# A change to a kernel

A Trainium2 kernel in Tile for eight cores. Each change is traced through the code before it is run; then its result is given, and at the end why.

## The inputs

From the reference program:

~~~python
D_MODEL = 1024
BATCH = 1
SEQ = 512
DEPTH = 2
GRID_W = 64
CTX_LEN = 256
N_MIXERS = 2
N_RWKV = (DEPTH + 1) // 2
N_GLA = DEPTH // 2
NORM_EPS = 1e-6
RWKV_HEAD = 64
RWKV_HEADS = D_MODEL // RWKV_HEAD
DECAY_LORA = 64
ICLR_LORA = 64
GATE_LORA = 128
RWKV_GN_EPS = 64e-5
GLA_HEADS = 4
GLA_QK = D_MODEL // 2
GLA_DK = GLA_QK // GLA_HEADS
GLA_DV = D_MODEL // GLA_HEADS
GLA_GATE_RANK = 16
GLA_GATE_NORM = 16.0
GLA_CHUNK = 64
GLA_CONV_CH = 2 * GLA_QK + D_MODEL
GLA_IN = GLA_CONV_CH + D_MODEL + 2 * GLA_GATE_RANK
CONV_K = 3
PEER_HEADS = 8
N_KEYS = 128
N_EXPERTS = N_KEYS * N_KEYS
PEER_QDIM = 256
PEER_TOPK = 16
PEER_BLOCK = 128
kernel_name = "hybrid_rwkv7_gla_peer_dit"
~~~

## The kernel

This version passes the check below. Parts that the changes do not touch are left out, as marked.

~~~python
import concourse.bass as bass
import concourse.tile as tile
from concourse import mybir
F = mybir.dt
ACT = mybir.ActivationFunctionType
ALU = mybir.AluOpType
AX = mybir.AxisListType
GRP = [list(range(8))]
ALL8 = ("core_a", "core_b", "hbm")
KB = 1024
def input_shard_spec():
    return {
        "ada_w": (None, None, ALL8),
        "ada_b": (None, ALL8),
        "rw_w1": (None, None, ALL8, None),
        "rw_a1": (None, None, ALL8, None),
        "rw_g1": (None, ALL8, None),
        "rw_w2": (None, None, None, ALL8),
        "rw_a2": (None, None, None, ALL8),
        "rw_g2": (None, None, ALL8),
        "rw_w0": (None, None, ALL8),
        "rw_a0": (None, None, ALL8),
# ... lines 23 to 32 left out
class K:
    def __init__(self, tc, ins, outs, big, per, psp):
        self.tc, self.nc, self.ins, self.outs = tc, tc.nc, ins, outs
        self.big, self.per, self.psp = big, per, psp
        self.n = 0
        self.cc = 0
    def b(self, name, shape, dt, off):
        self.n += 1
        return self.big.tile(shape, dt, name=f"{name}_{self.n}", offset=int(off * KB))
    def p(self, name, shape, dt):
        self.n += 1
        return self.per.tile(shape, dt, name=f"{name}_{self.n}")
    def hold(self, off, kb, dep, eng):
        t = self.b("hold", [128, int(kb * 256)], F.float32, off)
        (eng.copy if eng is self.nc.scalar else eng.tensor_copy)(t[0:1, 0:1], dep)
    def ps(self, shape, dt=F.float32):
        self.n += 1
        return self.psp.tile(shape, dt, name=f"ps_{self.n}", tag="ps")
    def dump(self, name, ap, shape, dt):
        if DBG:
            d = self.nc.dram_tensor(name, shape, dt)
            self.nc.sync.dma_start(d.ap() if hasattr(d, "ap") and callable(d.ap) else d[tuple(slice(None) for _ in shape)], ap)
    def gather(self, dst, src, pat):
        tc = self.tc
        with tc.collective(replica_groups=GRP, shared_outs=[dst], sems=1) as cc:
            inc = cc.remote_dma_broadcast_einops(dst, src, remote_sem=cc.sems[0], repeat=pat)
            cc.wait_inc(cc.sems[0], inc, acquire=[dst])
    def a2a(self, dst, src, pat):
        tc = self.tc
        with tc.collective(replica_groups=GRP, shared_outs=[dst], sems=1) as cc:
            inc = cc.remote_dma_broadcast_einops(dst, src, remote_sem=cc.sems[0], rearrange=pat)
            cc.wait_inc(cc.sems[0], inc, acquire=[dst])
    def rsqrt(self, y, x, t, iters=2):
        v = self.nc.vector
        v.tensor_scalar(t.bitcast(F.int32), x.bitcast(F.int32), 1, None, ALU.arith_shift_right)
        v.tensor_scalar(y.bitcast(F.int32), t.bitcast(F.int32), -1, 0x5F3759DF, ALU.mult, ALU.add)
        for _ in range(iters):
            v.scalar_tensor_tensor(t, x, -0.5, y, ALU.mult, ALU.mult)
            v.tensor_tensor(t, t, y, ALU.mult)
            v.scalar_tensor_tensor(y, t, 1.5, y, ALU.add, ALU.mult)
    def ars(self, y, x, scale, eps):
        self.nc.scalar.activation(y, x, ACT.Abs_reciprocal_sqrt, bias=self.eps[eps][:] if eps else 0.0, scale=scale)
    def table(self, f, dep=None):
        if dep is None:
            self.nc.scalar.activation(self.warm[:, 1:2], self.warm[:, 0:1], f)
        else:
            self.nc.scalar.activation(self.warm[:, 1:2], dep, f, scale=0.0, bias=self.warm[:, 0:1])
    def gate_turns(self, dep):
        g = self.nc.gpsimd
        t = self.p("idg", [128, 128], F.bfloat16)
        g.tensor_copy(t[0:1, 0:1], dep)
        g.tensor_copy(t[:], self.idb[:])
        self.idu = t
    def rstd_cols(self, x, n, off, sc, act=True):
        nc = self.nc
        ps = self.ps([128, n])
# ... lines 89 to 112 left out
        self.ones_r = self.p("ones_r", [128, 128], F.float32r)
        v.tensor_scalar(self.ones_r[:], idf[:], 0.0, 1.0, ALU.mult, ALU.add)
        self.ones_b = self.p("ones_b", [128, 128], F.bfloat16)
# ... lines 116 to 124 left out
    def flags(self):
        nc, v = self.nc, self.nc.vector
        f = self.p("flags", [128, 9], F.float32)
        v.memset(f[:], 1.0)
        v.memset(f[:, 0:1], 0.0)
        v.memset(f[:, 8:9], 0.0)
        pv = v.partition_id()
        self.fl = self.p("fl", [128, 2], F.float32)
        v.tensor_copy(self.fl[:, 0:1], f[:, bass.ds(pv, 1)])
        v.tensor_copy(self.fl[:, 1:2], f[:, bass.ds(pv + 1, 1)])
    def vectors(self):
        nc, I = self.nc, self.ins
        e = nc.sync
        rows = lambda ap: ap.rearrange("(k p) -> k p", p=128)
        self.Wa = self.b("vrows_a", [32, 128], F.bfloat16, 172)
        e.dma_start(self.Wa[0:8, :], rows(I["c"][0]))
        e.dma_start(self.Wa[8:16, :], rows(I["c_ctx"][:]))
        self.Ma = self.b("mrows_a", [12, 128], F.bfloat16, 173)
        e.dma_start(self.Ma[:], I["ada_b"][:, :].rearrange("l (j p) -> (l j) p", p=128))
        e.dma_start(self.Wa[16:32, :], I["norm_mix"][:, :].rearrange("l (k p) -> (l k) p", p=128))
    def vectors_mix(self):
        self.Wb = self.b("vrows_b", [72, 128], F.bfloat16, 172.5)
        self.nc.sync.dma_start(self.Wb[24:72, :], self.ins["rw_mix"][0].rearrange("j (k p) -> (j k) p", p=128))
    def vectors_late(self):
        nc, I = self.nc, self.ins
        e = nc.sync
        e.dma_start(self.Wb[0:16, :], I["norm_ffn"][:, :].rearrange("l (k p) -> (l k) p", p=128))
        e.dma_start(self.Wb[16:24, :], I["final_norm"][:].rearrange("(k p) -> k p", p=128))
        M = self.Mb = self.b("mrows_b", [9, 128], F.bfloat16, 173.5)
        for r, nm in ((0, "rw_k_k"), (1, "rw_k_a"), (3, "rw_ln_w"), (4, "rw_ln_b")):
            e.dma_start(M[r:r + 1, :], I[nm][:, :])
        e.dma_start(M[2:3, :], I["rw_r_k"][:, :, :].rearrange("a h k -> a (h k)"))
        e.dma_start(M[5:7, :], I["rw_w0"][0])
        e.dma_start(M[7:9, :], I["rw_a0"][0])
    def turn_rows(self, dst, src, n):
        pt = self.ps([128, 128], F.bfloat16)
        self.nc.tensor.transpose(pt[:, 0:n], src[:], self.idb[0:n, 0:n])
        self.nc.vector.tensor_copy(dst, pt[:, 0:n])
    def vectors2(self):
        nc = self.nc
        self.vt = self.p("vt", [128, 104], F.float32)
        self.mt = self.p("mt", [128, 21], F.float32)
        self.turn_rows(self.vt[:, 0:32], self.Wa, 32)
        th = self.p("th", [128, 16], F.float32)
        nc.scalar.activation(th[:], self.vt[:, 0:16], ACT.Tanh, scale=0.5)
        nc.vector.tensor_scalar(th[:], th[:], 0.5, 0.5, ALU.mult, ALU.add)
        self.sc = self.p("sc", [128, 8, 2], F.float16)
        nc.vector.tensor_tensor(self.sc[:].rearrange("p k s -> p s k"), th[:].rearrange("p (s k) -> p s k", s=2),
                                self.vt[:, 0:16].rearrange("p (s k) -> p s k", s=2), ALU.mult)
        self.turn_rows(self.mt[:, 9:21], self.Ma, 12)
    def vectors3(self):
        self.turn_rows(self.vt[:, 32:104], self.Wb, 72)
        self.turn_rows(self.mt[:, 0:9], self.Mb, 9)
        self.mur = self.b("mur", [128, 48, 96], F.float16, 166)
        for j in (1, 4, 5, 2, 0, 3):
            self.nc.scalar.copy(self.mur[:, 8 * j:8 * j + 8, :], self.vt[:, 56 + 8 * j:64 + 8 * j].unsqueeze(2).to_broadcast([128, 8, 96]))
    def ada_load(self, l, off):
        aw = self.b("adaw", [128, 8, 768], F.bfloat16, off)
        for h in range(4):
            self.nc.sync.dma_start(aw[:, 2 * h:2 * h + 2], self.ins["ada_w"][l, 256 * h:256 * h + 256].rearrange("(k p) e -> p k e", p=128))
        return aw
    def ada_mul(self, l, aw):
        nc = self.nc
        ps = self.ps([128, 12])
# ... lines 189 to 204 left out
    def modAB(self, l, kind, gcol):
        nc = self.nc
        A = self.p("modA", [128, 8, 2], F.float32)
        m = self.mod[l]
        nc.vector.scalar_tensor_tensor(A[:], m[:, 8 * kind + 8:8 * kind + 16, :], 1.0,
                                       self.vt[:, gcol:gcol + 8].unsqueeze(2).to_broadcast([128, 8, 2]), ALU.add, ALU.mult)
        return A, m[:, 8 * kind:8 * kind + 8, :]
# ... lines 212 to 219 left out
        pg = g.partition_id()
# ... lines 221 to 224 left out
    def stage_in(self):
        nc, v = self.nc, self.nc.vector
        ps = self.ps([128, 8, 128], F.bfloat16)
        for k in range(8):
            nc.tensor.transpose(ps[:, k, 0:100], self.xr[:, k * 128:k * 128 + 128], self.idb[0:100, 0:100])
        xP = self.xP = self.b("xP", [128, 8, 100], F.float32, 32)
        v.tensor_copy(xP[:], ps[:, :, 0:100])
    def stage_in2(self):
        nc, v, xP = self.nc, self.nc.vector, self.xP
        xT = self.xT = self.p("xT", [128, 8, 96], F.float32)
        rs = self.rstd_cols(xP[:], 100, 36, 40, False)
        nc.scalar.copy(xT[:, :, 0:64], xP[:, :, 1:65])
        nc.scalar.copy(xT[:, :, 64:96], xP[:, :, 67:99])
        xn = self.b("xn", [128, 8, 100], F.float32, 42)
        v.tensor_tensor(xn[:], xP[:], rs[:].unsqueeze(1).to_broadcast([128, 8, 100]), ALU.mult)
        self.xn = xn
    def w_rkv(self, j, wts, hs=(0, 1)):
        ws = wts.setdefault(j, [])
        for h in hs:
            w = self.b(f"wrkv{j}{h}", [128, 4, 1024], F.bfloat16, 64 + 16 * j + 8 * h)
            self.nc.sync.dma_start(w[:], self.ins["rw_w_rkv"][0, j, 512 * h:512 * h + 512].rearrange("(k p) e -> p k e", p=128))
            ws.append(w)
    def project0(self, wts):
        nc, v = self.nc, self.nc.vector
        A, B = self.modAB(0, 0, 16)
        xn = self.xn
        hP = self.b("hP", [128, 8, 100], F.float32, 46)
        for s, (lo, hi) in enumerate(((0, 66), (66, 100))):
# ... lines 253 to 274 left out
        ps = self.ps([128, 3, 96])
# ... lines 276 to 289 left out
        def proj(q, j):
            for half in range(2):
                ps = self.ps([128, 4, 96])
                for s in range(4):
                    S = 4 * half + s
                    for k in range(8):
                        nc.tensor.matmul(ps[:, s, :], lhsT=wts[q][k // 4][:, k % 4, S * 128:S * 128 + 128], rhs=xj[j][:, k, :], start=k == 0, stop=k == 7)
                nc.scalar.copy(src[:, 4 * half:4 * half + 4, q, :], ps[:])
# ... lines 298 to 339 left out
    def rwkv_consts(self):
        nc, v, g = self.nc, self.nc.vector, self.nc.gpsimd
        self.rst = self.b("rst", [128, 768], F.float32, 21.5)
        g.memset(self.rst[:], 1.0)
        g.memset(self.rst[:].rearrange("p (a b) -> p a b", a=6)[:, :, 0:1], 0.0)
# ... lines 345 to 362 left out
    def rwkv_zero(self, starts):
        g = self.nc.gpsimd
        if 0 not in starts:
            self.MKLB = self.b("MKLB", [128, 24, 512], F.float16, 127)
        for n in starts:
            m = self.MKLB[:, n:n + 5:2, :] if n < 18 else self.MKLB[:, n:n + 3, :]
            g.memset(m.bitcast(F.int32), 0)
            g.tensor_copy(m[:, :, 256:384], self.idh[:].unsqueeze(1).to_broadcast([128, 3, 128]))
    def mask_pool(self, d, dst, ps, off):
        t = self.b("pwt", [128, 4, 128], F.float32, off)
        self.nc.scalar.copy(t[:].rearrange("p a b -> p (a b)"), ps[:])
        o = dst.rearrange("p (q e t) -> p e q t", e=2, t=128)
        t = t[:].rearrange("p (q e) t -> p e q t", e=2)
        sg = 1 if d == 0 else -1
        for e, op in enumerate((ALU.is_gt, ALU.is_ge)):
            self.nc.gpsimd.affine_select(o[:, e], t[:, e], [[0, 2], [sg, 128]], op, 0.0, base=0, channel_multiplier=-sg)
        self.nc.gpsimd.affine_select(o[:, 0, 1], o[:, 0, 1], [[-1, 128]], ALU.not_equal, 1.0, base=0, channel_multiplier=1)
    def rwkv_zero2(self):
        self.ABD = self.b("ABD", [128, 12, 128], F.float16, 157)
        self.SBD = self.b("SBD", [128, 12, 128], F.float16, 160)
        for t in (self.ABD, self.SBD):
            self.nc.gpsimd.memset(t[:].rearrange("p a b -> p (a b)").bitcast(F.int32), 0)
    def decay_mul(self):
# ... lines 386 to 397 left out
        for d in range(2):
            B_ = base[d]
# ... lines 400 to 409 left out
    def decays(self, ta):
# ... lines 411 to 415 left out
        AA, C, E1s, E2s, E3s, ES, EC, DG, KD = self.dec = [[] for _ in range(9)]
        for d in range(2):
            B_ = base[d]
# ... lines 419 to 451 left out
    def rwkv(self):
# ... lines 453 to 458 left out
        def seq(x, q):
            return x[:, :, q, 64:96], x[:, :, q, 0:64]
        def both(t):
            return t[:, 0:256].rearrange("p (r t) -> p r t", r=8), t[:, 256:768].rearrange("p (r t) -> p r t", r=8)
        base, (AA, C, E1s, E2s, E3s, ES, EC, DG, KD) = self.base, self.dec
        R, Kt, V = (self.b(nm, [128, 768], F.float16, 166 + 1.5 * q) for q, nm in enumerate("rkv"))
        for dst, src in zip(both(V), seq(rkv, 2)):
            s.copy(dst, src)
        QK, KI, BI = [], [], []
# ... lines 468 to 472 left out
        KZ, BZ = [[None, None], [None, None]], [[None, None], [None, None]]
        def pad_k(d):
            for h in range(2):
                t = KZ[d][h] = self.b(f"KZ{d}{h}", [128, 6, 128], F.float32r, ((95, 98), (178, 9))[d][h])
                s.activation(t[:], KI[d][:].bitcast(F.float32), ACT.Copy, scale=self.bd[:, h:h + 1])
        def pad_b(d):
            for h in range(2):
                t = BZ[d][h] = self.b(f"BZ{d}{h}", [128, 6, 128], F.float32r, ((6, 92), (175, 12))[d][h])
                v.scalar_tensor_tensor(t[:], r3(AA[d]), self.bd[:, h:h + 1], r3(kk), ALU.mult, ALU.mult)
# ... lines 482 to 530 left out
        KV = self.b("KV", [128, 24, 128], F.float16, 112)
        MKLB = self.MKLB
        T = self.b("T", [128, 24, 128], F.float16, 80)
        TT = self.b("TT", [128, 24, 128], F.float16, 86)
        X = self.b("X", [128, 24, 128], F.float16, 92)
        tm = [[self.b(f"tm{d}{q}", [128, 6, 128], F.float16, 121 + 3 * d + 1.5 * (q - 1)) for q in (1, 2)] for d in range(2)]
        def tm_part(d, q, w):
            src = (QK, KI, BI)[q][d]
            ps = self.ps([128, 3, 128])
            for i in range(3):
                lhs = src[:, 3 * w + i, 0, :] if q == 0 else src[:, 3 * w + i, :]
                nc.tensor.matmul(ps[:, i, :], lhsT=lhs, rhs=DG[d][:, 3 * w + i, :], start=True, stop=True)
            if q:
                s.copy(tm[d][q - 1][:, 3 * w:3 * w + 3, :], ps[:])
            else:
                for h in range(2):
                    a0 = 12 * d + 6 * h + 3 * w
                    s.copy(KV[:, a0:a0 + 3, 0:64], ps[:, :, 64 * h:64 * h + 64])
        def t_start(w):
            d, sl = w // 2, slice(6 * w, 6 * w + 6)
            v.tensor_tensor(TT[:, sl, :], MKLB[:, sl, 256:384], bc(self.lvl[1 - d][:, 0, :], 6), ALU.mult)
            pt = self.ps([128, 6, 128], F.float16)
            for i in range(6):
                nc.tensor.transpose(pt[:, i, :], TT[:, 6 * w + i, :], self.idh[:])
            s.copy(T[:, sl, :], pt[:])
# ... lines 556 to 579 left out
        wg = self.b("wg", [128, 6, 128], F.float32, 104)
# ... lines 581 to 613 left out
        def stage_a(j, b):
            px = self.ps([128, 4, 128])
            for i in range(4):
                nc.tensor.matmul(px[:, i, :], lhsT=MKLB[:, 4 * b + i, 256:384], rhs=T[:, 4 * b + i, :], start=True, stop=True)
            v.tensor_tensor(X[:, 4 * b:4 * b + 4, :], px[:], bc(self.lvl[b // 3][:, j, :], 4), ALU.mult)
        def stage_b(j, b):
            if j < 6:
                p1 = self.ps([128, 4, 128])
                for i in range(4):
                    nc.tensor.matmul(p1[:, i, :], lhsT=TT[:, 4 * b + i, :], rhs=X[:, 4 * b + i, :], start=True, stop=True)
            p2 = self.ps([128, 4, 128])
            for i in range(4):
                nc.tensor.matmul(p2[:, i, :], lhsT=X[:, 4 * b + i, :], rhs=TT[:, 4 * b + i, :], start=True, stop=True)
            if j < 6:
                (v.tensor_copy if b % 3 == 0 else s.copy)(T[:, 4 * b:4 * b + 4, :], p1[:])
            s.copy(TT[:, 4 * b:4 * b + 4, :], p2[:])
# ... lines 630 to 636 left out
        NUW = self.b("NUW", [128, 24, 128], F.float16, 98)
# ... lines 638 to 645 left out
        BC = self.b("BC", [128, 12, 64], F.float32, 80)
        QT = self.b("QT", [128, 12, 128], F.float16, 83)
        for d in range(2):
# ... lines 649 to 656 left out
            for i in range(6):
                for h in range(2):
                    n = d * 12 + h * 6 + i
                    o = ps[64 * h:64 * h + 64, i, :]
                    nc.tensor.matmul(o, lhsT=tm[d][0][:, i, 64 * h:64 * h + 64], rhs=Vt[:, i, 64 * h:64 * h + 64], start=True, stop=False)
                    nc.tensor.matmul(o, lhsT=tm[d][1][:, i, 64 * h:64 * h + 64], rhs=NUW[:, n, 64:128], start=False, stop=True)
            s.copy(BC[:, 6 * d:6 * d + 6, :], ps[:])
        order = [[0, 1, 2, 3, 4, 5], [1, 0, 5, 4, 3, 2]]
        pY = [self.ps([128, 3, 128]) for _ in range(2)]
        for i in range(6):
            for h in range(2):
                o = pY[i // 3][:, i % 3, 64 * h:64 * h + 64]
                for d in range(2):
                    n = d * 12 + h * 6 + i
                    nc.tensor.matmul(o, lhsT=MKLB[:, n, 128:256], rhs=Vt[:, i, 64 * h:64 * h + 64], start=i % 3 + h + d == 0, stop=False, skip_group_check=True)
                    nc.tensor.matmul(o, lhsT=MKLB[:, n, 384:512], rhs=NUW[:, n, 64:128], start=False, stop=False, skip_group_check=True)
        S = self.b("S", [128, 12, 64], F.float32, 175)
        S16 = self.b("S16", [128, 12, 64], F.float16, 178)
        def q_t(d, q):
            ps = self.ps([128, 3, 128])
            for i in range(3):
                nc.tensor.matmul(ps[:, i, :], lhsT=self.idh[:], rhs=Rd[d][:, 3 * q + i, :], start=True, stop=False, skip_group_check=True)
                for h in range(2):
                    n = d * 12 + h * 6 + 3 * q + i
                    nc.tensor.matmul(ps[64 * h:64 * h + 64, i, :], lhsT=NUW[:, n, 0:64], rhs=MKLB[:, n, 384:512], start=False, stop=True, skip_group_check=True)
            s.copy(QT[:, 6 * d + 3 * q:6 * d + 3 * q + 3, :], ps[:])
        for step in range(5):
            for d in range(2):
                a_, b_ = 6 * d + order[d][step], 6 * d + order[d][step + 1]
                if step == 0:
                    v.tensor_copy(S[:, b_, :], BC[:, a_, :])
                else:
                    ps = self.ps([128, 64])
                    nc.tensor.matmul(ps[:], lhsT=self.ABD[:, a_, :], rhs=S16[:, a_, :], start=True, stop=True)
                    v.scalar_tensor_tensor(S[:, b_, :], S[:, a_, :], EC[d][:, a_ - 6 * d:a_ - 6 * d + 1], BC[:, a_, :], ALU.mult, ALU.add)
                    v.tensor_tensor(S[:, b_, :], S[:, b_, :], ps[:], ALU.add)
                v.tensor_copy(S16[:, b_, :], S[:, b_, :])
                for h in range(2):
                    s.copy(self.SBD[64 * h:64 * h + 64, b_, 64 * h:64 * h + 64], S[64 * h:64 * h + 64, b_, :])
            if step < 4:
                q_t(step // 2, step % 2)
        Y = self.b("Y", [128, 6, 128], F.float32, 92)
# ... lines 699 to 705 left out
        for q in range(2):
            sl = slice(3 * q, 3 * q + 3)
            for i in range(3 * q, 3 * q + 3):
                ds = [d for d in range(2) if order[d][0] != i]
                for d in ds:
                    nc.tensor.matmul(pY[q][:, i % 3, :], lhsT=QT[:, 6 * d + i, :], rhs=self.SBD[:, 6 * d + i, :], start=False, stop=d == ds[-1], skip_group_check=True)
            s.copy(Y[:, sl, :], pY[q][:])
            v.tensor_reduce(st[:, 0, 6 * q:6 * q + 6], hv(Y, q), AX.X, ALU.add)
            v.scalar_tensor_tensor(hv(Y, q), sb(0, q), -1.0 / 64, hv(Y, q), ALU.mult, ALU.add)
            s.activation(ysq[:, sl, :], Y[:, sl, :], ACT.Square)
            g.tensor_tensor(Yw[:, sl, :], Y[:, sl, :], wg[:, sl, :], ALU.mult)
        for q in range(2):
            v.tensor_reduce(st[:, 1, 6 * q:6 * q + 6], hv(ysq, q), AX.X, ALU.add)
# ... lines 719 to 736 left out
    def out_proj(self, zr, wo, n, l):
        nc, v = self.nc, self.nc.vector
        m2 = self.mod[l][:, 16:24, :]
        for q in range(2):
            ps = self.ps([128, 4, n])
            for o in range(4):
                for k in range(8):
                    nc.tensor.matmul(ps[:, o, :], lhsT=wo[:, k, (4 * q + o) * 128:(4 * q + o) * 128 + 128], rhs=zr[:, k, :], start=k == 0, stop=k == 7)
            self.resid(ps, m2, q, 0, n)
    def resid(self, ps, m, q, c0, n):
        nc, v = self.nc, self.nc.vector
        t = self.b("rsd", [128, 4, n], F.float32, 182.5)
        for s_, (lo, hi) in enumerate(((0, 64), (64, 96))):
            lo, hi = max(lo - c0, 0), min(hi - c0, n)
            if lo < hi:
                v.tensor_tensor(t[:, :, lo:hi], ps[:, :, lo:hi], m[:, 4 * q:4 * q + 4, s_:s_ + 1].to_broadcast([128, 4, hi - lo]), ALU.mult)
        x = self.xT[:, 4 * q:4 * q + 4, c0:c0 + n]
        v.tensor_tensor(x, x, t[:], ALU.add)
# ... lines 755 to 778 left out
        def finish():
            ps = self.ps([128, 2, 128], F.bfloat16)
            for e in range(2):
                nc.tensor.transpose(ps[:, e, :], kn[:, e, :], self.idb[:])
            v.tensor_copy(kT[:], ps[:])
        return finish
    def u_load(self, l):
        self.uT = self.b("uT", [128, 16, 8, 128], F.bfloat16, 32)
        for q in range(4):
            self.nc.sync.dma_start(self.uT[:, 4 * q:4 * q + 4], self.ins["peer_u"][l, 512 * q:512 * q + 512, :].rearrange("(i p) (k e) -> p i k e", p=128, e=128))
        self.idu = self.idb
        self.uj = [lambda eng=0, i=i: self.u_turn(i, eng) for i in range(16)]
    def u_turn(self, i, eng):
        nc, u = self.nc, self.uT
        ps = self.ps([128, 8, 128], F.bfloat16)
        for k in range(8):
            nc.tensor.transpose(ps[:, k, :], u[:, i, k, :], self.idu[:])
        (nc.scalar.copy if eng == 0 else nc.vector.tensor_copy)(u[:, i], ps[:])
    def turn(self, m, eng=0):
        for i in range(m):
            if self.uj:
                self.uj.pop(0)(i % 2 if eng is None else eng)
    def v_load(self, l, eng):
        self.vw = self.b("vw", [128, 16, 1024], F.bfloat16, 64)
        for q in range(4):
            eng.dma_start(self.vw[:, 4 * q:4 * q + 4, :], self.ins["peer_v"][l, 512 * q:512 * q + 512, :].rearrange("(i p) d -> p i d", p=128))
    def norm_h(self, l, kind, gcol, n, off):
        nc, v = self.nc, self.nc.vector
        A, B = self.modAB(l, kind, gcol)
        rs = self.rstd_cols(self.xT[:, :, 0:n], n, off, off + 3)
        xn = self.b("xn2", [128, 8, n], F.float32, off + 6)
        h = self.b("h2", [128, 8, n], F.float16, off + 4.5)
        parts = [(s_, lo, hi) for s_, (lo, hi) in enumerate(((0, 64), (64, 96))) if lo < n]
        for s_, lo, hi in parts:
            v.tensor_tensor(xn[:, :, lo:hi], self.xT[:, :, lo:hi], A[:, :, s_:s_ + 1].to_broadcast([128, 8, hi - lo]), ALU.mult)
        for s_, lo, hi in parts:
            e = nc.gpsimd if s_ else v
            e.tensor_tensor(xn[:, :, lo:hi], xn[:, :, lo:hi], rs[:, lo:hi].unsqueeze(1).to_broadcast([128, 8, hi - lo]), ALU.mult)
            e.tensor_tensor(h[:, :, lo:hi], xn[:, :, lo:hi], B[:, :, s_:s_ + 1].to_broadcast([128, 8, hi - lo]), ALU.add)
        return h
    def peer(self, l, n, tail, during_out=()):
        nc, v, s, g = self.nc, self.nc.vector, self.nc.scalar, self.nc.gpsimd
        h = self.norm_h(l, 3, 32 + 8 * l, n, 96)
        hA = self.b("hA", [128, 8, 8, n], F.float16, 144)
        self.gather(hA[:].rearrange("p r k t -> p r (k t)"), h[:].rearrange("p k t -> p (k t)"), "R p f -> S p R f")
        if self.uj:
            self.gate_turns(h[0:1, 7, n - 1:n])
# ... lines 826 to 830 left out
        for q in range(ng):
            for e in range(2):
                ps = self.ps([128, per, n])
                for k in range(8):
                    nc.tensor.matmul(ps[:], lhsT=self.wq[l][:, k, e * 128:e * 128 + 128], rhs=hA[:, per * q:per * q + per, k, :], start=k == 0, stop=k == 7)
                (s.copy if e else v.tensor_copy)(qT[:, e, w * q:w * q + w], ps[:].rearrange("p a b -> p (a b)"))
        act = self.b("act", [128, 16, 2, 8, nh], F.float16, 96)
        def act_job(il, q):
            ps = self.ps([128, per, n])
            for k in range(8):
                nc.tensor.matmul(ps[:], lhsT=self.uT[:, il, k, :], rhs=hA[:, per * q:per * q + per, k, :], start=k == 0, stop=k == 7)
            s.activation(act[:, il, :, per * q:per * q + per, :].rearrange("p f r t -> p r f t"),
                         ps[:].rearrange("p r (f t) -> p r f t", f=2), ACT.Gelu)
        jobs = [lambda il=il, q=q: act_job(il, q) for il in range(16) for q in range(ng)]
        def fill(m):
            for _ in range(m):
                if jobs:
                    jobs.pop(0)()
        sp = self.b("spk", [128, nb * 2, 128], F.int32, 120)
        v16 = self.b("v16", [128, nb, 2, 16], F.float32, 127)
        for b2 in range(nb // 2):
            ps = self.ps([128, 4, 128])
            for i in range(4):
                b_, e = 2 * b2 + i // 2, i % 2
                nc.tensor.matmul(ps[:, i, :], lhsT=qT[:, e, b_ * 128:b_ * 128 + 128], rhs=self.kT[l][:, e, :], start=True, stop=True)
            v.scalar_tensor_tensor(sp[:, 4 * b2:4 * b2 + 4, :], ps[:].bitcast(F.int32), -128, self.fi[:].unsqueeze(1).to_broadcast([128, 4, 128]),
                                   ALU.bitwise_and, ALU.bitwise_or)
# ... lines 858 to 880 left out
        for e in range(2):
            t = self.b(f"rep{e}", [128, nb, 16, 16], F.float16, 136 + 3 * e)
            s.copy(t[:], ih[:, :, e, :].unsqueeze(3).to_broadcast([128, nb, 16, 16]))
            rep.append(t)
        c16 = self.b("c16", [128, nb, 16], F.float32, 132)
        for hh in range(nb):
            wk = self.b("mrc", [128, 54], F.float32, 128 + 0.5 * (hh % 2))
            v.max(c16[:, hh, 0:8], cand[:, hh, :])
            v.match_replace(wk[:], c16[:, hh, 0:8], cand[:, hh, :], -3.0e38)
            v.max(c16[:, hh, 8:16], wk[:])
        ex = self.b("ex", [128, 2, nb, 16], F.float32, 132.5)
        v.tensor_tensor(ex[:, 0], c16[:], c16[:, :, 0:1].to_broadcast([128, nb, 16]), ALU.subtract)
# ... lines 893 to 897 left out
        cf = self.b("cf", [128, 2, nb * 16], F.float16, 135.5)
        cc = c16[:].rearrange("p a b -> p (a b)").bitcast(F.int32)
        v.tensor_scalar(cd[:, 0, :], cc, 255, 4, ALU.bitwise_and, ALU.logical_shift_right)
        v.tensor_scalar(cd[:, 1, :], cc, 15, None, ALU.bitwise_and)
        v.tensor_copy(cf[:], cd[:])
        for e in range(2):
# ... lines 904 to 916 left out
        pt = self.ps([48, nb, 128], F.float16)
        for b_ in range(nb):
            nc.tensor.transpose(pt[:, b_, :], g3[:, b_].rearrange("p e j -> p (e j)"), self.idh[:])
        rs_ = self.b("rts", [48, nt], F.float16, 175)
        rr = self.b("rtr", [48, 8, n], F.float16, 177)
        v.tensor_copy(rs_[:], pt[:].rearrange("p a b -> p (a b)"))
        self.a2a(rr[:], rs_[:].rearrange("p (o t) -> p o t", o=8), "R p S f -> S p R f")
        fill(2)
        pg = self.ps([128, 3, n])
        for e in range(3):
            for hh in range(8):
                nc.tensor.matmul(pg[:, e, :], lhsT=self.sel[:, e, 112 - 16 * hh:240 - 16 * hh], rhs=rr[:, hh, :], start=hh == 0, stop=hh == 7)
        gT = self.b("gT", [128, 3, n], F.float16, 173)
        v.tensor_copy(gT[:], pg[:])
        Gr = []
        for hf in range(2):
            Gs = self.b(f"Gs{hf}", [128, 8, 16, nh], F.float16, 12 * hf)
            for c in range(nh // 16):
                A = self.b("ohA", [128, 128, 16], F.float16, 156 + 8 * (c % 2))
                B = self.b("ohB", [128, 128, 16], F.float16, 160 + 8 * (c % 2))
# ... lines 937 to 950 left out
            self.a2a(gr[:].rearrange("p r l t -> p r (l t)"), Gs[:].rearrange("p o l t -> p o (l t)"), "R p S f -> S p R f")
            Gr.append(gr)
        fill(99)
        if during_out:
# ... lines 955 to 960 left out
        for hf in range(2):
# ... lines 962 to 972 left out
            self.a2a(oc[:].rearrange("p r k t -> p r (k t)"), os_[:].rearrange("p o k t -> p o (k t)"), "R p S f -> S p R f")
            orc.append(oc)
        self.table(ACT.Abs_reciprocal_sqrt, os_[:, 0, 7, 0:1])
        if l == 0:
# ... lines 977 to 982 left out
    def peer_sum(self, l, n, hf, oc):
        nh = n // 2
        for q in range(2):
            ps = self.ps([128, 4, nh])
            for r in range(8):
                self.nc.tensor.matmul(ps[:], lhsT=self.idh[:], rhs=oc[:, r, 4 * q:4 * q + 4, :], start=r == 0, stop=r == 7)
            self.resid(ps, self.mod[l][:, 40:48, :], q, nh * hf, nh)
    def gla_load(self):
# ... lines 991 to 994 left out
        W = I["gla_w_in"][0]
        wg = self.wg = self.b("wgla", [128, 8, 544], F.bfloat16, 144)
        re = lambda ap: ap.rearrange("(k p) e -> p k e", p=128)
        C = I["gla_conv"][0].rearrange("a b o c -> (a b o) c")
        G = self.b("grows", [30, 128], F.bfloat16, 152.5)
# ... lines 1000 to 1003 left out
        e.dma_start(G[29:30, :], I["gla_head_norm"][:, bass.ds((pid % 2) * 128, 128)])
        gk = self.gk = self.b("gku", [33, 2, 128], F.bfloat16, 153)
        v.memset(gk[:], 0.0)
        for d in range(2):
            e.dma_start(gk[16 * d:16 * d + 16, d, :], I["gla_gk_up"][0, d][:, bass.ds(hd, 128)])
        e.dma_start(gk[32:33, :, :], I["gla_gk_b"][:, :, bass.ds(hd, 128)])
        self.tri = self.p("tri", [128, 2, 132], F.float16)
        mf = self.p("mgf", [128, 2, 128], F.float16)
        for d in range(2):
# ... lines 1013 to 1017 left out
            v.tensor_copy(T[:, 130:132], T[:, 0:128].rearrange("p (a b) -> p a b", a=2)[:, :, li])
        e.dma_start(wg[:, :, 0:128], re(W[:, bass.ds(hd, 128)]))
        e.dma_start(wg[:, :, 128:256], re(W[:, bass.ds(hd + 512, 128)]))
        e.dma_start(wg[:, :, 256:384], re(W[:, bass.ds(pid * 128 + 1024, 128)]))
        e.dma_start(wg[:, :, 384:512], re(W[:, bass.ds(pid * 128 + 2048, 128)]))
        e.dma_start(wg[:, :, 512:544], re(W[:, 3072:3104]))
        pt = self.ps([128, 32], F.bfloat16)
        nc.tensor.transpose(pt[:, 0:30], G[:, :], self.idb[0:30, 0:30])
        gv = self.gv = self.p("gv", [128, 30], F.float32)
        v.tensor_copy(gv[:], pt[:, 0:30])
        half = self.p("gvh", [128, 28], F.float32)
        v.tensor_scalar(half[:, 0:27], gv[:, 0:27], 0.5, None, ALU.mult)
        v.tensor_scalar(half[:, 27:28], gv[:, 29:30], 0.5, None, ALU.mult)
        self.hn2 = half[:, 27:28]
        self.dg = self.b("diag", [128, 27, 128], F.float16, 156)
        self.ghalf = half
    def gla_diag(self, lo, hi):
        for i in range(lo, hi):
            self.nc.vector.tensor_scalar(self.dg[:, i, :], self.idh[:], self.ghalf[:, i:i + 1], None, ALU.mult)
    def gla_wo(self):
        self.wo1 = self.b("wo1", [128, 8, 1024], F.bfloat16, 0)
        self.nc.sync.dma_start(self.wo1[:], self.ins["gla_w_o"][0].rearrange("(k p) e -> p k e", p=128))
    def gla(self):
        nc, v, s, g = self.nc, self.nc.vector, self.nc.scalar, self.nc.gpsimd
        h = self.norm_h(1, 0, 24, 96, 113)
        hA = self.b("hAg", [128, 8, 8, 96], F.float16, 120)
        self.gather(hA[:].rearrange("p r k t -> p r (k t)"), h[:].rearrange("p k t -> p (k t)"), "R p f -> S p R f")
        wg = self.wg
        self.gate_turns(h[0:1, 7, 63:64])
        self.turn(16, None)
        self.table(ACT.Softplus, h[:, 7, 63:64])
        self.hold(64, 32, hA[0:1, 0, 0, 0:1], g)
        self.v_load(1, nc.sync)
        fin = self.wq_load(1, 24, hA[0:1, 0, 0, 0:1])
        self.hold(0, 16, hA[0:1, 0, 0, 0:1], g)
        self.gla_wo()
        zl, zc = [], []
        for i in range(3):
            t = self.b(f"zl{i}", [128, 10, 66], F.float16, 132 + 1.5 * i)
            g.memset(t[:].rearrange("p a b -> p (a b)").bitcast(F.int32), 0)
            zl.append(t)
            if i:
                t = self.b(f"zc{i}", [128, 258], F.float16, 136 + 0.75 * i)
                g.memset(t[:].bitcast(F.int32), 0)
            zc.append(t)
        def proj(c0, m, lat):
            n, o, w = (512, 0, 64) if lat else (256, 64, 32)
            ps = self.ps([m, 8, w])
            for k in range(8):
                nc.tensor.matmul(ps[:], lhsT=wg[:, k, c0:c0 + m], rhs=hA[:, :, k, o:o + w], start=k == 0, stop=k == 7)
            return ps
        lr = self.b("lr", [33, 768], F.float16, 138.5)
        g.memset(lr[32:33, :], 1.0)
        s.copy(lr[0:32, 0:256].rearrange("p (a b) -> p a b", a=8), proj(512, 32, False)[:])
        s.copy(lr[0:32, 256:768].rearrange("p (a b) -> p a b", a=8), proj(512, 32, True)[:])
        la = self.b("la", [128, 6, 256], F.float16, 102)
        for i in range(3):
            ps = self.ps([128, 2, 256])
            for e in range(2):
                nc.tensor.matmul(ps[:, e, :], lhsT=lr[:, 256 * i + 128 * e:256 * i + 128 * e + 128], rhs=self.gk[:].rearrange("p d e -> p (d e)"), start=True, stop=True)
            s.activation(la[:, 2 * i:2 * i + 2, :], ps[:], ACT.Softplus, scale=-1.0)
        self.table(ACT.Exp, la[:, 5, 0:1])
        q, k, vv = (self.b(nm, [128, 768], F.float32, 108 + 3 * i) for i, nm in enumerate("qkv"))
        v16 = self.b("v16g", [128, 768], F.float16, 165)
        outs = [q, k, vv]
        def load_conv(i):
            ps = proj(128 * i, 128, True)
            v.tensor_copy(zl[i][:, 1:9, 1:65], ps[:])
            if i:
                ps = proj(128 * i, 128, False)
                v.tensor_copy(zc[i][:, 1:257].rearrange("p (a b) -> p a b", a=8), ps[:])
        def conv(i):
            o = outs[i]
            r = v16 if i == 2 else o
            ps = self.ps([128, 8, 64])
            for t in range(9):
                a, b_ = t // 3, t % 3
                nc.tensor.matmul(ps[:], lhsT=self.dg[:, 9 * i + t, :], rhs=zl[i][:, a:a + 8, b_:b_ + 64], start=t == 0, stop=t == 8)
            pf = ps[:].rearrange("p a b -> p (a b)")
            s.activation(o[:, 256:768], pf, ACT.Tanh)
            v.scalar_tensor_tensor(r[:, 256:768], o[:, 256:768], 1.0, pf, ALU.add, ALU.mult)
            if i:
                ps = self.ps([128, 256])
                for t in range(3):
                    nc.tensor.matmul(ps[:], lhsT=self.dg[:, 9 * i + 3 + t, :], rhs=zc[i][:, t:t + 256], start=t == 0, stop=t == 2)
                s.activation(o[:, 0:256], ps[:], ACT.Tanh)
                v.scalar_tensor_tensor(r[:, 0:256], o[:, 0:256], 1.0, ps[:], ALU.add, ALU.mult)
        AT = self.b("ATg", [128, 2, 4, 128], F.float16, 171)
        g.memset(AT[:].rearrange("p a b c -> p (a b c)").bitcast(F.int32), 0)
# ... lines 1107 to 1109 left out
        for d in range(2):
            pd = [self.ps([128, 3, 132]) for _ in range(2)]
            for i in range(6):
                nc.tensor.matmul(pd[i // 3][:, i % 3, :], lhsT=la[:, i, 128 * d:128 * d + 128], rhs=self.tri[:, d, :], start=True, stop=True)
            Ds.append(pd)
        load_conv(1)
        conv(1)
        load_conv(2)
        conv(2)
        S16 = self.b("S16g", [128, 2, 8, 128], F.bfloat16, 173)
        order = [list(range(12)), [3, 2, 1, 0] + list(range(11, 3, -1))]
        Sst = [self.b(f"Sg{d}", [128, 2, 128], F.float32, 177 + d) for d in range(2)]
        KDs, KT, E1s, Gf = [], [], [], []
        for d in range(2):
            E2 = self.b(f"E2g{d}", [128, 768], F.float32, (99, 105)[d])
# ... lines 1125 to 1130 left out
            v.tensor_tensor(kd[:], k[:], E2[:], ALU.mult)
            G = self.p("gg", [128, 12], F.float32)
            if d == 0:
                v.tensor_tensor(G[:, 1:12], exx[:, 0, 1:12], exx[:, 1, 0:11], ALU.mult)
            else:
                v.tensor_tensor(G[:, 0:11], exx[:, 0, 0:11], exx[:, 1, 1:12], ALU.mult)
                v.tensor_tensor(G[:, 11:12], exx[:, 0, 11:12], exx[:, 1, 0:1], ALU.mult)
            kt = self.b(f"kt{d}", [128, 6, 128], F.bfloat16, (142, 179)[d])
            pt = self.ps([128, 6, 128], F.bfloat16)
            for i in range(6):
                nc.tensor.transpose(pt[:, i, :], kd[:, i * 128:i * 128 + 128], self.idb[:])
            s.copy(kt[:], pt[:])
            KDs.append(kd), KT.append(kt), E1s.append(E1), Gf.append(G)
        Vt = self.b("Vtg", [128, 6, 128], F.float16, 166.5)
        pt = self.ps([128, 6, 128], F.float16)
        for i in range(6):
            nc.tensor.transpose(pt[:, i, :], v16[:, i * 128:i * 128 + 128], self.idh[:])
        s.copy(Vt[:], pt[:])
        for d in range(2):
            s.activation(E1s[d][:, 0:128], Ds[d][0][:, 2, 0:128], ACT.Exp, scale=1.0 / 16, bias=lns[:])
            s.activation(E1s[d][:, 128:512].rearrange("p (a b) -> p a b", a=3), Ds[d][1][:, :, 0:128], ACT.Exp, scale=1.0 / 16, bias=lns[:])
        load_conv(0)
        pg = proj(384, 128, True)
        conv(0)
        qds, qdec = [], []
        for d in range(2):
            qd = self.b(f"qd{d}", [128, 512], F.bfloat16, 16 + d)
            g.tensor_tensor(qd[:], q[:, 256:768], E1s[d][:], ALU.mult)
            qds.append(qd)
        for d in range(2):
            qe = self.b(f"qe{d}", [128, 512], F.float16, 18 + d)
            g.tensor_tensor(qe[:].rearrange("p (a b) -> p a b", a=8), qds[d][:].rearrange("p (a b) -> p a b", a=8),
                            Gf[d][:, 4:12].unsqueeze(2).to_broadcast([128, 8, 64]), ALU.mult)
            qdec.append(qe)
        for z in range(12):
            for d in range(2):
                ch, S, kt = order[d][z], Sst[d], KT[d]
                if z >= 4:
                    s.copy(S16[:, d, ch - 4, :], S[:, z % 2, :])
                if z == 11:
                    continue
                r0 = 64 * (ch % 2)
                ps = self.ps([128, 128])
                nc.tensor.matmul(ps[:], lhsT=kt[r0:r0 + 64, ch // 2, :], rhs=Vt[r0:r0 + 64, ch // 2, :], start=True, stop=True)
                nx = S[:, (z + 1) % 2, :]
                if z == 0:
                    v.tensor_copy(nx, ps[:])
                else:
                    v.scalar_tensor_tensor(nx, S[:, z % 2, :], Gf[d][:, ch:ch + 1], ps[:], ALU.mult, ALU.add)
        for d in range(2):
            ps = self.ps([128, 4, 128])
            for i in range(4):
                nc.tensor.matmul(ps[:, i, :], lhsT=KDs[d][:, 256 + i * 128:384 + i * 128], rhs=qds[d][:, i * 128:i * 128 + 128], start=True, stop=True)
            v.copy_predicated(AT[:, d, :, :], self.mg[d][:].unsqueeze(1).to_broadcast([128, 4, 128]), ps[:])
        src = self.b("osg", [128, 8, 2, 64], F.float16, 140)
        tg = self.b("tgg", [128, 512], F.float32, 163)
        s.activation(tg[:], pg[:].rearrange("p a b -> p (a b)"), ACT.Tanh, scale=0.5)
        v.scalar_tensor_tensor(tg[:], tg[:], 1.0, pg[:].rearrange("p a b -> p (a b)"), ALU.add, ALU.mult)
        v.tensor_scalar(src[:, :, 1, :], tg[:].rearrange("p (a b) -> p a b", a=8), self.hn2, None, ALU.mult)
        po = self.ps([128, 4, 128])
        for i in range(4):
            mm = []
            for d in range(2):
                mm.append((po[:, i, :], Vt[:, 2 + i, :], AT[:, d, i, :]))
            for d in range(2):
                for e in range(2):
                    ch = 2 * i + e
                    mm.append((po[:, i, 64 * e:64 * e + 64], S16[:, d, ch, :], qdec[d][:, 64 * ch:64 * ch + 64]))
            for z, (o, a_, b_) in enumerate(mm):
                nc.tensor.matmul(o, lhsT=a_, rhs=b_, start=z == 0, stop=z == len(mm) - 1, skip_group_check=True)
        s.copy(src[:, :, 0, :], po[:].rearrange("p i (e t) -> p (i e) t", e=2))
        self.table(ACT.Abs_reciprocal_sqrt, src[:, 7, 0, 63:64])
        rcv = self.b("org", [128, 8, 2, 64], F.float16, 146)
        self.a2a(rcv[:].rearrange("p r e t -> p r (e t)"), src[:].rearrange("p o e t -> p o (e t)"), "R p S f -> S p R f")
        on = self.b("on", [128, 8, 64], F.float32, 156)
        v.tensor_tensor(on[:], rcv[:, :, 0, :], rcv[:, :, 1, :], ALU.mult)
        osq = self.b("osq", [128, 8, 64], F.float32r, 150)
        s.activation(osq[:], rcv[:, :, 0, :], ACT.Square)
        ps = self.ps([128, 4, 64])
        for hh in range(4):
            for e in range(2):
                nc.tensor.matmul(ps[:, hh, :], lhsT=self.ones_r[:], rhs=osq[:, 2 * hh + e, :], start=e == 0, stop=e == 1)
        y = self.b("ysg", [128, 4, 64], F.float32, 153)
        self.ars(y[:], ps[:], 1.0 / 256, 1e-6)
        fin()
        zr = self.b("zrg", [128, 8, 64], F.float16, 158)
        v.tensor_tensor(zr[:].rearrange("p (a e) t -> p a e t", e=2), on[:].rearrange("p (a e) t -> p a e t", e=2),
                        y[:].unsqueeze(2).to_broadcast([128, 4, 2, 64]), ALU.mult)
        self.out_proj(zr, self.wo1, 64, 1)
    def final(self, hf, oc):
        nc, v, s = self.nc, self.nc.vector, self.nc.scalar
        self.peer_sum(1, 64, hf, oc)
        x = self.xT[:, :, 32 * hf:32 * hf + 32]
        o = 144 + 12 * hf
        xn = self.b("xnf", [128, 8, 32], F.float32, o)
        v.tensor_tensor(xn[:], x, self.vt[:, 48:56].unsqueeze(2).to_broadcast([128, 8, 32]), ALU.mult)
        rs = self.rstd_cols(x, 32, o + 1, o + 2)
        xb = self.b("xbf", [128, 8, 32], F.bfloat16, o + 4)
        v.tensor_tensor(xb[:], xn[:], rs[:].unsqueeze(1).to_broadcast([128, 8, 32]), ALU.mult)
        ps = self.ps([128, 2, 128], F.bfloat16)
        for k in range(8):
            q = 32 * (k // 2)
            nc.tensor.transpose(ps[q:q + 32, k % 2, :], xb[:, k, :], self.idb[:])
        mine = self.b("fmine", [128, 256], F.bfloat16, o + 5)
        s.copy(mine[:], ps[:].rearrange("p a b -> p (a b)"))
        allo = self.b("fall", [128, 8, 256], F.bfloat16, o + 6)
        self.gather(allo[:], mine[:], "R p f -> S p R f")
        dst = self.outs[0][0].rearrange("(r f t) (q d) -> f q t r d", f=2, t=32, q=4)
        for q in range(4):
            (nc.sync, nc.scalar)[q % 2].dma_start(dst[hf, q], allo[32 * q:32 * q + 32])
DBG = False
def kernel(tc, ins, outs):
    nc = tc.nc
    with tc.sbuf_pool(name="per", bufs=1) as per, tc.sbuf_pool(name="big", bufs=1) as big, tc.psum_pool(name="psp", bufs=8) as psp:
        k = K(tc, ins, outs, big, per, psp)
        k.mod, k.wq, k.kT = {}, {}, {}
# ... lines 1247 to 1297 left out
        ps = k.ps([128, 256])
# ... lines 1299 to 1313 left out
~~~

## The check

Each version is built for the chip and then run in the instruction-level simulator with its race detector on. The run must end, and the outputs must be finite and agree with the reference within bounds. A version can fail by a data race, a semaphore race, a deadlock, NaN or inf, wrong values, a read of memory that it has not written, or a refusal by the build. The simulator fills memory that was never written with NaN and refuses most reads of bytes that still belong to an earlier tile. Tile gives a tile its slot at its first write; tiles of one tag take their slots in the order in which the code first writes them, while other ready work may be reordered; a deadlock over slots is found when the kernel is built.

## Change 1, to the kernel above

~~~diff
--- before.py
+++ after.py
@@ -1041,8 +1041,19 @@
         nc, v, s, g = self.nc, self.nc.vector, self.nc.scalar, self.nc.gpsimd
         h = self.norm_h(1, 0, 24, 96, 113)
         hA = self.b("hAg", [128, 8, 8, 96], F.float16, 120)
-        self.gather(hA[:].rearrange("p r k t -> p r (k t)"), h[:].rearrange("p k t -> p (k t)"), "R p f -> S p R f")
         wg = self.wg
+        lr = self.b("lr", [33, 8, 96], F.float16, 138.5)
+        g.memset(lr[:], 1.0)
+        lo = self.p("lrown", [32, 96], F.float16)
+        ps = self.ps([32, 96])
+        for k in range(8):
+            nc.tensor.matmul(ps[:], lhsT=wg[:, k, 512:544], rhs=h[:, k, :], start=k == 0, stop=k == 7)
+        s.copy(lo[:], ps[:])
+        with self.tc.collective(replica_groups=GRP, shared_outs=[hA[:], lr[0:32]], sems=2) as cc:
+            i0 = cc.remote_dma_broadcast_einops(hA[:].rearrange("p r k t -> p r (k t)"), h[:].rearrange("p k t -> p (k t)"), remote_sem=cc.sems[0], repeat="R p f -> S p R f")
+            i1 = cc.remote_dma_broadcast_einops(lr[0:32], lo[:], remote_sem=cc.sems[1], repeat="R p f -> S p R f")
+            cc.wait_inc(cc.sems[0], i0, acquire=[hA[:]])
+            cc.wait_inc(cc.sems[1], i1, acquire=[lr[0:32]])
         self.gate_turns(h[0:1, 7, 63:64])
         self.turn(16, None)
         self.table(ACT.Softplus, h[:, 7, 63:64])
@@ -1066,15 +1077,11 @@
             for k in range(8):
                 nc.tensor.matmul(ps[:], lhsT=wg[:, k, c0:c0 + m], rhs=hA[:, :, k, o:o + w], start=k == 0, stop=k == 7)
             return ps
-        lr = self.b("lr", [33, 768], F.float16, 138.5)
-        g.memset(lr[32:33, :], 1.0)
-        s.copy(lr[0:32, 0:256].rearrange("p (a b) -> p a b", a=8), proj(512, 32, False)[:])
-        s.copy(lr[0:32, 256:768].rearrange("p (a b) -> p a b", a=8), proj(512, 32, True)[:])
         la = self.b("la", [128, 6, 256], F.float16, 102)
         for i in range(3):
             ps = self.ps([128, 2, 256])
             for e in range(2):
-                nc.tensor.matmul(ps[:, e, :], lhsT=lr[:, 256 * i + 128 * e:256 * i + 128 * e + 128], rhs=self.gk[:].rearrange("p d e -> p (d e)"), start=True, stop=True)
+                nc.tensor.matmul(ps[:, e, :], lhsT=lr[:, 4 * e:4 * e + 4, 64:96] if i == 0 else lr[:, 4 * i - 4 + 2 * e:4 * i - 2 + 2 * e, 0:64], rhs=self.gk[:].rearrange("p d e -> p (d e)"), start=True, stop=True)
             s.activation(la[:, 2 * i:2 * i + 2, :], ps[:], ACT.Softplus, scale=-1.0)
         self.table(ACT.Exp, la[:, 5, 0:1])
         q, k, vv = (self.b(nm, [128, 768], F.float32, 108 + 3 * i) for i, nm in enumerate("qkv"))
@@ -1082,7 +1089,7 @@
         outs = [q, k, vv]
         def load_conv(i):
             ps = proj(128 * i, 128, True)
-            v.tensor_copy(zl[i][:, 1:9, 1:65], ps[:])
+            (v.tensor_copy if i else s.copy)(zl[i][:, 1:9, 1:65], ps[:])
             if i:
                 ps = proj(128 * i, 128, False)
                 v.tensor_copy(zc[i][:, 1:257].rearrange("p (a b) -> p a b", a=8), ps[:])
@@ -1149,19 +1156,6 @@
         for d in range(2):
             s.activation(E1s[d][:, 0:128], Ds[d][0][:, 2, 0:128], ACT.Exp, scale=1.0 / 16, bias=lns[:])
             s.activation(E1s[d][:, 128:512].rearrange("p (a b) -> p a b", a=3), Ds[d][1][:, :, 0:128], ACT.Exp, scale=1.0 / 16, bias=lns[:])
-        load_conv(0)
-        pg = proj(384, 128, True)
-        conv(0)
-        qds, qdec = [], []
-        for d in range(2):
-            qd = self.b(f"qd{d}", [128, 512], F.bfloat16, 16 + d)
-            g.tensor_tensor(qd[:], q[:, 256:768], E1s[d][:], ALU.mult)
-            qds.append(qd)
-        for d in range(2):
-            qe = self.b(f"qe{d}", [128, 512], F.float16, 18 + d)
-            g.tensor_tensor(qe[:].rearrange("p (a b) -> p a b", a=8), qds[d][:].rearrange("p (a b) -> p a b", a=8),
-                            Gf[d][:, 4:12].unsqueeze(2).to_broadcast([128, 8, 64]), ALU.mult)
-            qdec.append(qe)
         for z in range(12):
             for d in range(2):
                 ch, S, kt = order[d][z], Sst[d], KT[d]
@@ -1177,6 +1171,19 @@
                     v.tensor_copy(nx, ps[:])
                 else:
                     v.scalar_tensor_tensor(nx, S[:, z % 2, :], Gf[d][:, ch:ch + 1], ps[:], ALU.mult, ALU.add)
+        load_conv(0)
+        pg = proj(384, 128, True)
+        conv(0)
+        qds, qdec = [], []
+        for d in range(2):
+            qd = self.b(f"qd{d}", [128, 512], F.bfloat16, 16 + d)
+            v.tensor_tensor(qd[:], q[:, 256:768], E1s[d][:], ALU.mult)
+            qds.append(qd)
+        for d in range(2):
+            qe = self.b(f"qe{d}", [128, 512], F.float16, 18 + d)
+            (g if d else v).tensor_tensor(qe[:].rearrange("p (a b) -> p a b", a=8), qds[d][:].rearrange("p (a b) -> p a b", a=8),
+                            Gf[d][:, 4:12].unsqueeze(2).to_broadcast([128, 8, 64]), ALU.mult)
+            qdec.append(qe)
         for d in range(2):
             ps = self.ps([128, 4, 128])
             for i in range(4):
@@ -1188,28 +1195,27 @@
         v.scalar_tensor_tensor(tg[:], tg[:], 1.0, pg[:].rearrange("p a b -> p (a b)"), ALU.add, ALU.mult)
         v.tensor_scalar(src[:, :, 1, :], tg[:].rearrange("p (a b) -> p a b", a=8), self.hn2, None, ALU.mult)
         po = self.ps([128, 4, 128])
-        for i in range(4):
-            mm = []
-            for d in range(2):
+        mm = []
+        for d in range(2):
+            for ch in range(8):
+                mm.append((po[:, ch // 2, 64 * (ch % 2):64 * (ch % 2) + 64], S16[:, d, ch, :], qdec[d][:, 64 * ch:64 * ch + 64]))
+        for d in range(2):
+            for i in range(4):
                 mm.append((po[:, i, :], Vt[:, 2 + i, :], AT[:, d, i, :]))
-            for d in range(2):
-                for e in range(2):
-                    ch = 2 * i + e
-                    mm.append((po[:, i, 64 * e:64 * e + 64], S16[:, d, ch, :], qdec[d][:, 64 * ch:64 * ch + 64]))
-            for z, (o, a_, b_) in enumerate(mm):
-                nc.tensor.matmul(o, lhsT=a_, rhs=b_, start=z == 0, stop=z == len(mm) - 1, skip_group_check=True)
+        for z, (o, a_, b_) in enumerate(mm):
+            nc.tensor.matmul(o, lhsT=a_, rhs=b_, start=z == 0, stop=z == len(mm) - 1, skip_group_check=True)
         s.copy(src[:, :, 0, :], po[:].rearrange("p i (e t) -> p (i e) t", e=2))
         self.table(ACT.Abs_reciprocal_sqrt, src[:, 7, 0, 63:64])
         rcv = self.b("org", [128, 8, 2, 64], F.float16, 146)
         self.a2a(rcv[:].rearrange("p r e t -> p r (e t)"), src[:].rearrange("p o e t -> p o (e t)"), "R p S f -> S p R f")
         on = self.b("on", [128, 8, 64], F.float32, 156)
         v.tensor_tensor(on[:], rcv[:, :, 0, :], rcv[:, :, 1, :], ALU.mult)
-        osq = self.b("osq", [128, 8, 64], F.float32r, 150)
+        osq = self.b("osq", [128, 8, 64], F.bfloat16, 150)
         s.activation(osq[:], rcv[:, :, 0, :], ACT.Square)
         ps = self.ps([128, 4, 64])
         for hh in range(4):
             for e in range(2):
-                nc.tensor.matmul(ps[:, hh, :], lhsT=self.ones_r[:], rhs=osq[:, 2 * hh + e, :], start=e == 0, stop=e == 1)
+                nc.tensor.matmul(ps[:, hh, :], lhsT=self.ones_b[:], rhs=osq[:, 2 * hh + e, :], start=e == 0, stop=e == 1)
         y = self.b("ysg", [128, 4, 64], F.float32, 153)
         self.ars(y[:], ps[:], 1.0 / 256, 1e-6)
         fin()
~~~

### Trace

Step 1. Hunks in order.
- Gather hunk: `lr` becomes [33, 8, 96] f16 at 138.5 and is written earlier. A new `lo` goes in the `per` pool, with one new `ps` bank. One collective with two semaphores replaces the `gather` call.
- lr hunk: the two `proj(512, ...)` projections and their copies go. The gate matmul's `lhsT` gets new indices.
- `load_conv(0)` evacuates through `s.copy`.
- `load_conv(0)`, `pg`, `conv(0)`, `qd` and `qe` move behind the z loop, and some of their work moves from gpsimd to vector.
- The `po` accumulation is reordered, with one start flag.
- `osq` becomes bf16, with `ones_b` as its weights.

Step 2. Bytes of `lr`. 8*96*2 = 1536 B, so it covers 138.5 to 140 KB, exactly as [33, 768] f16 did. `hA` is 12288 B, 120 to 132. `zl2` ends at 135 + 1.29, `zc2` at 137.5 + 0.504 = 138.004, and `src` starts at 140. Nothing live overlaps. Between the new and the old place of the first write the code touches in `big`, besides `h`, `hA` and `wg`, uT at 32, the hold and `vw` at 64, the hold and `wo1` at 0, the call `wq_load(1, 24, ...)`, zl and zc. No printed range among them meets 138.5 to 140. The body of `wq_load` is left out. Earlier owners, such as `rep0` and `rep1` at 136 and 139 in `peer`, are released through Tile's dependencies before the memset.

Step 3. Local projection. `ps` is [32, 96]; `lhsT=wg[:, k, 512:544]` gives M = 32, and `rhs=h[:, k, :]` gives N = 96. k = 0 starts, k = 7 stops, and 384 B fit one bank. Dtypes are bf16 weights and f16 moving, as in `proj`. `h` is a complete tile: `norm_h` writes columns 0:64 on vector and 64:96 on gpsimd. `wg` is `self.wg`, assigned in `gla_load`, whose printed DMAs fill columns 0:544. `s.copy(lo[:], ps[:])` fills all of `lo` before it is sent. Rounding matches the old path: fp32 PSUM to f16 once.

Step 4. Does the transfer put each rank where the reader expects it? Destination `lr[0:32]` is [32, 8, 96], source `lo` is [32, 96], pattern "R p f -> S p R f". This is the same rank form as `self.gather(allo[:], mine[:], ...)` with [128, 8, 256] from [128, 256]. So lr[p, r, t] holds rank r's token t. Fewer than 128 partitions also appear in the 48-partition a2a of `peer`.

Step 5. Could a remote write land before the local `g.memset(lr[:], 1.0)` and be wiped? `lr[0:32]` is listed in `shared_outs`, so the collective counts as a writer of that region, and the memset precedes it in the code as a write to the same tile. Tile orders write after write. The peers' permission to write rests on the collective's ready signal, as it does for `hA`. Row 32 is outside the remote region and stays 1.0, which the bias row `gk[32:33]` needs.

Step 6. Semaphores. `i0` counts on `cc.sems[0]` and `i1` on `cc.sems[1]`; each wait uses its own increment, with `acquire=[hA[:]]` and `acquire=[lr[0:32]]`. The Trainium skill's DMA page warns that two DMAs in flight on one semaphore can satisfy a wait with each other's counts. Here each transfer has its own semaphore, so that mixing cannot occur.

Step 7. Gate matmul columns. Old context columns were 32*r + t. For i = 0, e = 0, columns 0:128 were ranks 0 to 3, now `lr[:, 0:4, 64:96]`; e = 1 is ranks 4 to 7. The latent part was 256 + 64*r + t. For i = 1, e = 0 the new slice is ranks 0:2; for e = 1 ranks 2:4. For i = 2, 4*2-4+2 = 6 gives ranks 6:8 at e = 1. Each has 128 columns: 4*32 or 2*64. K is 33 on both operands. The stationary operand now has two free dimensions with a 96-element outer step. The SBUF page describes an operand as one start address plus step/count pairs, so such a pattern encodes: partition, 4 by 96, 32 by 1. Nothing printed shows a builder check against it, though no other printed stationary operand has this form.

Step 8. Moved conv block. Is `q` or `E1s` read before it is written? `E1s` is written by the two scalar activations just above; `conv(0)` now writes `q` before the `qd` multiplies. The z loop reads `Gf`, `KT`, `Vt` and `Sst`, none of them made by the moved block. `Gf` is written in the earlier d loop, and its columns 4:12 feed `qe`. The z loop allocates S16 at 173 to 177 and Sst at 177 and 178; the moved block writes q at 108 to 111, zl0 at 132, and qd/qe at 16 to 20. First-write order changes only between disjoint ranges. `wg` and `dg` are needed a little longer, but their next overlappers (`rcv`, `on`, `osq`, `zr`) come after `po`.

Step 9. PSUM slots. There are eight `ps` slots. The four `Ds` banks are read last by the E1s activations, before the z loop. Each of the 22 z tiles (z = 0 to 10, two directions) is consumed at once by vector. At z = 0 it is copied; at z = 5 it is combined and S16 copied; at z = 11 only the S16 copy runs. Afterwards `pg` stays open while the conv tile, two KD tiles and `po` come: at most five. `pg` is read by the `tg` activation, which does not need `po`. No cycle appears. The S ring's scalar read and later vector overwrite are tile accesses that Tile orders.

Step 10. Engine legality. `s.copy` reads PSUM and writes f16 in SBUF. `qd` and `qe` have SBUF operands starting at partition 0, so neither vector's quadrant rule nor gpsimd's lack of PSUM matters. For d = 1 gpsimd reads `qds[1]` that vector wrote, a dependency Tile tracks.

Step 11. `po`. Does a single start lose sums? It is 4*128*4 = 2048 B, one bank. The first matmul (d = 0, ch = 0) writes columns 0:64 with start, and per the PSUM page that clears the bits of the whole bank over the quadrants written; M = 128, so all four. ch = 1 to 7 find clear bits and overwrite 64:512. d = 1 accumulates on all eight ranges, then eight matmuls of `Vt` with `AT` accumulate over 128 columns each. The last, z = 23, stops. Every column gets the same six terms per block as before, and no second start clears anything.

Step 12. `osq` in bf16: 1 KB at 150 inside the old 2 KB range. Each mean square averages 256 values, with relative rounding of at most 2^-8 each and fp32 accumulation, so the error in `y` is likely small. `ones_b` is declared in the printed constants as bf16 [128, 128]; its fill lies in the left-out lines, so its value cannot be confirmed here.

Step 13. Space. `lo` adds 192 B per partition to `per`; its total cannot be formed from the printed lines.

Step 14. Weighing. No step led to a failure. The riskiest new access is the remote write into `lr[0:32]`, closed by `shared_outs=[hA[:], lr[0:32]]` and `cc.wait_inc(cc.sems[1], i1, acquire=[lr[0:32]])`. Residual risk lies in the two-dimensional stationary operand and in the two-transfer collective at build time. The forecast is a pass.

Verdict before the run: it passes the check (chance of passing: 77 in 100).

### Result

The version was refused by the build.

~~~text
AssertionError: matmul: the stationary operand (lhsT) lowers to [[768, 33], [96, 4], [1, 32]], which must be a [K, M] pattern with exactly one free dimension (got 3 dims including the partition dim); slice or rearrange lhsT so its free dims merge (the compiler back end: "RHS AP can only have one free dimension")
~~~

## Trying a fix

The build refuses the stationary operand of the first gate matmul. The message's [768, 33] is the partition dimension, [96, 4] four ranks and [1, 32] their context tokens: the slice `lr[:, 4 * e:4 * e + 4, 64:96]` at `i == 0`. Rank rows of 96 elements keep 32 tokens from merging with the next rank's. The latent slices, two ranks of 64 tokens with step 96, break the same rule in that line. Step 7 judged this pattern encodable. The new [33, 8, 96] layout set it off. A repair must give `lhsT` a single free dimension, here 128 adjacent columns. Packing on arrival does so: the transfer keeps its [32, 8, 96] landing tile, and two scalar copies fill a [33, 768] `lr`, so the matmul shape is the one that passed. It needs neither a third transfer nor smaller column tiles.

~~~diff
--- before.py
+++ after.py
@@ -1043,6 +1043,5 @@
         hA = self.b("hAg", [128, 8, 8, 96], F.float16, 120)
         wg = self.wg
-        lr = self.b("lr", [33, 8, 96], F.float16, 138.5)
-        g.memset(lr[:], 1.0)
+        lrg = self.b("lrg", [32, 8, 96], F.float16, 138.5)
         lo = self.p("lrown", [32, 96], F.float16)
         ps = self.ps([32, 96])
@@ -1050,9 +1049,9 @@
             nc.tensor.matmul(ps[:], lhsT=wg[:, k, 512:544], rhs=h[:, k, :], start=k == 0, stop=k == 7)
         s.copy(lo[:], ps[:])
-        with self.tc.collective(replica_groups=GRP, shared_outs=[hA[:], lr[0:32]], sems=2) as cc:
+        with self.tc.collective(replica_groups=GRP, shared_outs=[hA[:], lrg[:]], sems=2) as cc:
             i0 = cc.remote_dma_broadcast_einops(hA[:].rearrange("p r k t -> p r (k t)"), h[:].rearrange("p k t -> p (k t)"), remote_sem=cc.sems[0], repeat="R p f -> S p R f")
-            i1 = cc.remote_dma_broadcast_einops(lr[0:32], lo[:], remote_sem=cc.sems[1], repeat="R p f -> S p R f")
+            i1 = cc.remote_dma_broadcast_einops(lrg[:], lo[:], remote_sem=cc.sems[1], repeat="R p f -> S p R f")
             cc.wait_inc(cc.sems[0], i0, acquire=[hA[:]])
-            cc.wait_inc(cc.sems[1], i1, acquire=[lr[0:32]])
+            cc.wait_inc(cc.sems[1], i1, acquire=[lrg[:]])
         self.gate_turns(h[0:1, 7, 63:64])
         self.turn(16, None)
@@ -1078,9 +1077,13 @@
                 nc.tensor.matmul(ps[:], lhsT=wg[:, k, c0:c0 + m], rhs=hA[:, :, k, o:o + w], start=k == 0, stop=k == 7)
             return ps
+        lr = self.b("lr", [33, 768], F.float16, 140)
+        g.memset(lr[32:33, :], 1.0)
+        s.copy(lr[0:32, 0:256].rearrange("p (a b) -> p a b", a=8), lrg[:, :, 64:96])
+        s.copy(lr[0:32, 256:768].rearrange("p (a b) -> p a b", a=8), lrg[:, :, 0:64])
         la = self.b("la", [128, 6, 256], F.float16, 102)
         for i in range(3):
             ps = self.ps([128, 2, 256])
             for e in range(2):
-                nc.tensor.matmul(ps[:, e, :], lhsT=lr[:, 4 * e:4 * e + 4, 64:96] if i == 0 else lr[:, 4 * i - 4 + 2 * e:4 * i - 2 + 2 * e, 0:64], rhs=self.gk[:].rearrange("p d e -> p (d e)"), start=True, stop=True)
+                nc.tensor.matmul(ps[:, e, :], lhsT=lr[:, 256 * i + 128 * e:256 * i + 128 * e + 128], rhs=self.gk[:].rearrange("p d e -> p (d e)"), start=True, stop=True)
             s.activation(la[:, 2 * i:2 * i + 2, :], ps[:], ACT.Softplus, scale=-1.0)
         self.table(ACT.Exp, la[:, 5, 0:1])
~~~

Every gate `lhsT` is again 33 partitions by 128 adjacent columns, in the old token order. The packed `lr` takes 1536 B, 140 to 141.5 KB, below `kt0` at 142; `src` reuses those bytes only after the gate matmuls. The landing tile stays at 138.5 and, like `hA`, needs no local write first. Left-out tiles near 140 are a small risk. Larger is a second fault that the early refusal hid, in the two-transfer collective, the `per` total or the reordered `po`. Chance of passing: 77 in 100.

The patched version was refused by the build.

~~~text
ValueError: Not enough space for pool "big" with 184 kb per partition, max_allocated=0 in MemoryType.SB. There was 183.875 kb per partition left
Pool allocated at kernel.py:1253
~~~

### A second try, on top of the first

The run shows that the first fault is gone and one it hid now appears: the refused slice is no longer reported, and allocation fails instead. The message says `big` needs 184 kb per partition and 183.875 are left, 0.125 kb or 128 B too few. `per` is allocated before `big`. The first try added its tiles by offset in `big`, ending at 141.5 KB at most, below its 184, so they cannot raise this. The change itself adds one `per` tile, `lo`, [32, 96] in f16, 96 * 2 = 192 B. Without it the kernel fitted; 192 - 128 leaves a margin of 64 B. Step 13 left this total open. A repair must find these 128 B; taking `lo` out of `per` does. The gap in `big` between the packed `lr`, ending at 141.5, and `kt0` at 142 has 512 B. `src` later covers it, after the send, which Tile makes it await.

~~~diff
--- before.py
+++ after.py
@@ -1044,5 +1044,5 @@
         wg = self.wg
         lrg = self.b("lrg", [32, 8, 96], F.float16, 138.5)
-        lo = self.p("lrown", [32, 96], F.float16)
+        lo = self.b("lrown", [32, 96], F.float16, 141.5)
         ps = self.ps([32, 96])
         for k in range(8):
~~~

With `lo` gone, `per` returns to its old size and `big` gets its 184 kb. `lo` spans 141.5 to 141.6875 KB and is the source of one send; `rep1` from `peer` is finished there, and `src` comes much later. A left-out tile still read at those bytes would delay it, or deadlock the build if that read depends on it. The two-semaphore collective and the reordered `po` have not yet been run, so a third fault remains possible. Chance of passing: 80 in 100.

The patched version passed the check.

The run confirms both cures together: the packed `lr` and `lo` in `big` build and run clean, though not on a chip. It tests no other offset, nor `lo` moved without the packed `lr`. The patch cures the faults for the check; it gives up reading received data directly, since two copies return. The first cause says that "two scalar copies fill a [33, 768] `lr`"; they fill rows 0:32, and `g.memset(lr[32:33, :], 1.0)` fills row 32.

## Why change 1 failed

The rule comes from the builder, which quotes the compiler back end: outside DoubleRow, a stationary operand has exactly one free dimension once its free dims merge. Rank rows merge where the slice takes whole rows; a run of 32 or 64 adjacent tokens of each does not. Before the change, the two copies that packed the projections into flat columns kept `lhsT` within it.

The second rule is space: what `per` takes is no longer there for `big`.

On a chip. The build refuses this version, so no program exists and nothing reaches a chip.

The trace in hindsight. Step 7 went wrong. It worked out the pattern, "partition, 4 by 96, 32 by 1", and closed it with "so such a pattern encodes". It took the SBUF page's general account of operands for permission on the weights port, and let the absence of a printed check close the question.

The printed code pointed the other way. Every `lhsT` printed in the kernel before the change has one free dimension, such as `wg[:, k, c0:c0 + m]` or `kt[r0:r0 + 64, ch // 2, :]`, while moving operands freely have two, as in `rhs=hA[:, :, k, o:o + w]`. The tensor engine page also describes the weight load by a single column count. Step 14 did list this operand as a residual risk, yet ranked the remote write above it.

Step 13 counted `lo` rightly and left the total of `per` open, but step 14 did not carry it as a risk, and it was the second refusal. Placing `lo` by offset in `big`, as the patched version does, would have avoided the unknown total.

Step 11 also misstates a count, without effect on the result: a 128-column block of `po` gets six matmuls, as before, but each column gets four terms, two from `S16` and two from `Vt`.

To carry over. When a change gives a matmul outside DoubleRow a new `lhsT` slice, for instance from a received or re-laid-out buffer, write out its [step, count] pairs and check that the free dimensions merge into one; a pattern that is accepted as `rhs` is no evidence for the stationary side. When a pool's total cannot be formed, count any new tile in it as a risk, or place the tile at an offset known to be free.
